# A change to a kernel

A Trainium2 kernel in raw Bass. Each change is traced through the code before it is run; then its result is given, and at the end why.

## The inputs

From the reference program:

~~~python
D_MODEL = 1024
BATCH = 1
SEQ = 256
DEPTH = 2
CHUNK = 64
SB_BLOCK = 128
EPS = 1e-6
GLA_HEADS = 4
GLA_HEAD_K = 64
GLA_HEAD_V = 128
GLA_DK = GLA_HEADS * GLA_HEAD_K
GLA_DV = GLA_HEADS * GLA_HEAD_V
GLA_GATE_RANK = 16
GLA_GATE_NORMALIZER = 16.0
SB_HEADS = 8
SB_HEAD_DIM = 64
SB_D = SB_HEADS * SB_HEAD_DIM
MIX_WIDTH = GLA_DV + SB_D
IN_WIDTH = 2 * GLA_DK + 2 * GLA_DV + GLA_GATE_RANK + 3 * SB_D
CONV_WIDTH = 31
D_FF = -(-8 * D_MODEL // (3 * 256)) * 256
N_EVEN = (DEPTH + 1) // 2
N_ODD = DEPTH // 2
DEPTH_2 = 1
GRID_W = 64
CTX_LEN = 256
MLA_HEADS = 4
MLA_Q_LORA = 256
MLA_KV_LORA = 128
MLA_NOPE = 128
MLA_ROPE = 64
MLA_V = 128
MLA_WIDTH = MLA_HEADS * MLA_V
ROPE_BASE = 10000.0
ATTN_BLOCK = 128
HG_HEADS = 4
HG_K = 128
HG_V = 64
HG_WIDTH = HG_HEADS * HG_V
HG_CHUNK = 64
FN_GROUPS = 4
FN_GROUP_DIM = 64
FN_WIDTH = FN_GROUPS * FN_GROUP_DIM
MIX_WIDTH_2 = MLA_WIDTH + HG_WIDTH + FN_WIDTH
FFN_HIDDEN = -(-8 * D_MODEL // (3 * 256)) * 256
O_CQ = 0
def setup_inputs(seed=0):
    out = dict(first_inputs(seed))
    for name, value in second_inputs(seed + 1).items():
        if name != "x":
            out[name + "_2"] = value
    return out
def setup_inputs(seed=0):
    import zlib
    import numpy as np
    out = dict(_drawn_inputs(seed))
    spreads = {}
    factors = {'hy_sb_q_norm': 4.834,
     'hy_sb_k_norm': 5.265,
     'cv_b_pw1': 5.537,
     'cv_b_dw': 2.832,
     'cv_ln_b': 5.964,
     'cv_b_pw2': 3.645,
     'ctx_2': 3.852,
     'b_mod_2': 2.721,
     'norm1_g_2': 8.0,
     'norm2_g_2': 16.706,
     'q_norm_g_2': 8.0,
     'kv_norm_g_2': 8.0,
     'hg_norm_g_2': 8.0}
    for name, (base, spread) in spreads.items():
        noise = np.random.default_rng([zlib.crc32(name.encode()), seed]).standard_normal(out[name].shape)
        drawn = base * np.exp(spread * noise) if base else spread * noise
        out[name] = __import__('jax').numpy.asarray(drawn.astype(out[name].dtype))
    for name, factor in factors.items():
        out[name] = (out[name] * factor).astype(out[name].dtype)
    return out
~~~

## The kernel

This version passes the check below. Parts that the changes do not touch are left out, as marked.

~~~python
from contextlib import ExitStack
import numpy as np
P = 128
D, T, KT = 1024, 256, 8
FT = 22
BLK = 16
UNIT = BLK * P
SLOTS, RAW_SLOTS = 3, 2
CHUNK = 64
TAPS = 31
ON_DVE = 1
TAPS_BY = (0, 3, 6, 11, 16, 21, 26, 31)
EPS = 1e-6
N_IN1, N_OUT, N_PW1, N_IN2 = 12, 4, 8, 11
N_FFN = 33
# ... lines 16 to 19 left out
U_FFN = [U_OUT1 + N_OUT, 0, 0]
U_PW1 = U_FFN[0] + N_FFN
U_PW2 = U_PW1 + N_PW1
# ... lines 23 to 49 left out
def program(nc, A):
# ... lines 51 to 54 left out
    with ExitStack() as ctx:
        sems = {}
        def S(name):
            if name not in sems:
                sems[name] = ctx.enter_context(nc.semaphore(name))
            return sems[name]
        base = -(-nc.sbuf_base // 64) * 64
        def at(name, kib, cols, dt=F32, parts=P):
            return nc.alloc_sbuf_tensor_at(name, [parts, cols], dt, offset=base + int(kib * 1024))
        raw = at("raw", 0, RAW_SLOTS * UNIT)[:, :].rearrange("p (s n) -> p s n", s=RAW_SLOTS)
        w_hi = at("w_hi", 16, SLOTS * UNIT, F32R)[:, :].rearrange("p (s n) -> p s n", s=SLOTS)
        w_lo = at("w_lo", 40, SLOTS * UNIT, F32R)[:, :].rearrange("p (s n) -> p s n", s=SLOTS)
# ... lines 67 to 72 stand in the diff
        h_lo = at("h_lo", 124, 4 * T, F32R)[:, :].rearrange("p (j f t) -> p j f t", j=2, f=2)
        RSK = at("RSK", 136.875, 2)[:, :]
        SG = at("SG", 128, 2 * T)[:, :].rearrange("p (f t) -> p f t", f=2)
        HF = at("HF", 130, 2 * T)[:, :].rearrange("p (f t) -> p f t", f=2)
        XT = at("XT", 112, 2 * D)[:, :].rearrange("p (t d) -> p t d", t=2)
        SSQ = SG[:, 0, 0:4]
        RS = at("RS", 132, T)[:, :]
# ... lines 80 to 95 left out
        PS = ctx.enter_context(nc.psum_tensor("PS", [P, 8, 512], F32))[:, :, :]
# ... lines 97 to 123 left out
        U4 = [at(f"U4{r}", kib, 4 * PACKT)[:, :].rearrange("p (g t) -> p g t", g=4)
              for r, kib in enumerate((120, 124.5, 104, 190))]
        PADT = T + 32
        CU = at("CU", 156, KT * PADT)[:, :].rearrange("p (k t) -> p k t", k=KT)
        PWR = at("PWR", 177, 4 * T)[:, :].rearrange("p (f t) -> p f t", f=2)
        SIG = at("SIG", 166, 2 * T)[:, :].rearrange("p (f t) -> p f t", f=2)
        CTX = at("CTX", 168, KT * T)[:, :].rearrange("p (k t) -> p k t", k=KT)
# ... lines 131 to 136 stand in the diff
        QQ = at("QQ", 128, 1024)[:, :]
        KC = at("KC", 172, 1024)[:, :]
        XO = at("XO", 176, 6 * T)[:, :].rearrange("p (n t) -> p n t", n=6)
        CKV = at("CKV", 182, 1024)[:, :].rearrange("p (n t) -> p n t", n=2)
        HI = at("HI", 186, 1024)[:, :].rearrange("p (s t n) -> p (s t) n", s=2, t=2)
        mlw = at("mlw", 140, N_MLW)[:, :]
# ... lines 143 to 195 left out
        def split_hi(act, u, slot, rslot, n):
            act.wait_ge(S(f"raw_loaded{rslot}"), n * 16)
            if not (isinstance(u, int) and u < SLOTS):
                act.wait_ge(S("unit_done"), u - (SLOTS - 1))
            nc.scalar.activation(w_hi[:, slot, :], raw[:, rslot, :], ACT.Copy).then_inc(S("hi_done"), 1)
        def split_lo(dve, u, slot, rslot):
            dve.wait_ge(S("hi_done"), u + 1)
            dve.tensor_tensor(w_lo[:, slot, :], raw[:, rslot, :], w_hi[:, slot, :].bitcast(F32),
                              ALU.subtract).then_inc(S("lo_done"), 1)
        def hi(act, u):
            if u < UNITS:
                split_hi(act, u, u % SLOTS, u % RAW_SLOTS, u // RAW_SLOTS + 1)
        def lo(dve, u):
            if u < UNITS:
                split_lo(dve, u, u % SLOTS, u % RAW_SLOTS)
        def split_mm(out, H, L, xh, xl, start, stop, **kw):
            nc.tensor.matmul(out, H, xh, start=start, stop=False, **kw)
            nc.tensor.matmul(out, H, xl, start=False, stop=False, **kw)
            return nc.tensor.matmul(out, L, xh, start=False, stop=stop, **kw)
        def idle_products(bank, n):
            for _ in range(n):
                nc.tensor.matmul(PS[:, bank, :], zero[:, 0:P], zero, start=True, stop=True)
        def wblk(slot, b):
            return w_hi[:, slot, b * P:(b + 1) * P], w_lo[:, slot, b * P:(b + 1) * P]
        def feature_unit(slot, outs, src, wait_k=None, middle=None, mixed=False):
            for nb in range(2):
                if nb == 1 and middle is not None:
                    middle()
                for k in range(KT):
                    if nb == 0 and wait_k is not None:
                        wait_k(k)
# ... lines 227 to 232 stand in the diff
                if k == 2 and after_two is not None:
                    after_two()
                blocks = [wblk(slot, nb * KT + k) for nb in range(2)]
                wait_hi(k)
                for nb, (H, L) in enumerate(blocks):
                    nc.tensor.matmul(outs[nb], H, a_hi[:, k, src, :], start=k == 0 and not (one_bank and nb), stop=False,
                                     skip_group_check=True)
                    nc.tensor.matmul(outs[nb], L, a_hi[:, k, src, :], start=False, stop=False, skip_group_check=True)
                wait_lo(k)
                for nb, (H, L) in enumerate(blocks):
                    last = nc.tensor.matmul(outs[nb], H, a_lo[:, k, src, :], start=False, stop=k == KT - 1,
                                            skip_group_check=True)
            return last
        def token_unit(slot, outs, wait_k=None, middle=None):
            for n, (s, t, out) in enumerate(outs):
                if n == 1 and middle is not None:
                    middle()
                for k in range(KT):
                    if n == 0 and wait_k is not None:
                        wait_k(k)
                    wh, wl = (w[:, slot, k * 256:(k + 1) * 256] for w in (w_hi, w_lo))
                    xh, xl = (a[:, k, s, t * P:(t + 1) * P] for a in (a_hi, a_lo))
                    nc.tensor.matmul(out, xh, wh, start=k == 0, stop=False)
                    nc.tensor.matmul(out, xl, wh, start=False, stop=False)
                    last = nc.tensor.matmul(out, xh, wl, start=False, stop=k == KT - 1)
            return last
# ... lines 259 to 266 left out
        HALF = {0: 0, 1: 0, 2: 0, 3: 0}
# ... lines 268 to 277 left out
        def norm_factor(act, n, after):
# ... lines 279 to 281 left out
            else:
                rs, ss = RS, PS[:, NORM_ROW.get(n, 6), 0:T]
            nc.scalar.activation(rs, ss, ACT.Ln, scale=1.0 / D, bias=prm_eps).then_inc(S("norm_ln"), 1)
            act.wait_ge(S("norm_ln"), n + 1)
            nc.scalar.activation(rs, rs, ACT.Exp, scale=-0.5).then_inc(S("norm_rs"), 1)
            if after:
                table(after)
        def norm_act(act, n, shift=None, split=True, before=None, after=None, meanwhile=None, units=None,
# ... lines 290 to 307 left out
            for j in range(4):
                if shift is None:
                    act.wait_ge(S("norm_hn"), 8 * NORM_HN[n] + 2 * j + 2)
                    nc.scalar.activation(a_hi[:, 2 * j:2 * j + 2, 0, :], HN[:, 2 * j:2 * j + 2, :], ACT.Copy)\
                        .then_inc(S("norm_hi"), 1)
                else:
                    for k in (2 * j, 2 * j + 1):
                        act.wait_ge(S("norm_hn"), 8 * NORM_HN[n] + k + 1)
                        nc.scalar.activation(a_hi[:, k, 0, :], HN[:, k, :], ACT.Identity, bias=shift(k))\
# ... lines 317 to 338 left out
        def ctx_hi(act, j):
            for k in (2 * j, 2 * j + 1):
                act.wait_ge(S("ctx_hn"), k + 1)
                i = nc.scalar.activation(a_hi[:, k, 1, :], HN[:, k, :], ACT.Identity, bias=MOD[:, k, 1:2])
            i.then_inc(S("ctx_hi_done"), 1)
        def ctx_lo(dve, j):
            dve.wait_ge(S("ctx_hi_done"), j + 1)
            for k in (2 * j, 2 * j + 1):
                i = dve.scalar_tensor_tensor(a_lo[:, k, 1, :], HN[:, k, :], MOD[:, k, 1:2],
                                             a_hi[:, k, 1, :].bitcast(F32), ALU.add, ALU.subtract)
            i.then_inc(S("act_lo"), 1)
        def folded_act(act, n, before=None, after=None, units=None, last=None):
# ... lines 351 to 353 left out
            for j in range(4):
# ... lines 355 to 357 left out
                for k in (2 * j, 2 * j + 1):
                    i = nc.scalar.activation(a_hi[:, k, HALF[n], :], X[:, k, :], ACT.Copy, scale=g[:, k:k + 1])
# ... lines 360 to 362 left out
            if last is not None:
                hi(act, last)
# ... lines 365 to 382 left out
        def wait_bank(eng, f, b):
            if b == 3:
                eng.wait_ge(S("unit_done"), U_FFN[f] + N_FFN)
# ... lines 386 to 424 left out
        def token_sums(pe, n, banks):
            row = NORM_ROW.get(n, 6)
            for b in banks:
                t, e = b // 2, b % 2
                if b == 0:
                    pe.wait_ge(S("norm_rs"), n)
# ... lines 431 to 457 left out
        def fold_squares(dve, n):
            for i, w in enumerate((4, 2, 1) if n else (4, 2)):
                first = i == 0
                dve.wait_ge(*((S("norm_sq"), 4 * n + 4) if first else (S("sq_folded"), SQ_FOLDS.get(n - 1, 0) + i)))
                dve.tensor_tensor(SQ[:, 0:w, :], SQ[:, 0:w, :], SQ[:, w:2 * w, :], ALU.add).then_inc(S("sq_folded"), 1)
        def fold_pair(dve, n):
            dve.wait_ge(S("norm_sq"), 4 * n + 2)
            dve.tensor_tensor(SQ[:, 0:2, :], SQ[:, 0:2, :], SQ[:, 2:4, :], ALU.add).then_inc(S("sq_folded"), 1)
        def norm_pe(pe, n):
            if n:
                pe.wait_ge(S("norm_rs"), n)
            pe.wait_ge(S("sq_folded"), SQ_FOLDS[n])
            tiles = (0, 1) if n == 0 else (0, 1, 4, 5, 6, 7)
            for k in tiles:
                if k in (4, 6):
                    pe.wait_ge(S("norm_sq"), 4 * n + k // 2 + 1)
                i = nc.tensor.matmul(PS[:, 6, 0:T], ones, SQ[:, k, :], start=k == 0, stop=k == tiles[-1],
                                     skip_group_check=True)
            i.then_inc(S("norm_ss"), 1)
        def norm_tokens_pe(pe, n):
            pe.wait_ge(S("norm_rs"), n)
# ... lines 479 to 482 left out
        def norm_dve(dve, n, gain, shift):
            dve.wait_ge(S("norm_rs"), n + 1)
            if n == 4:
                wait_laid(dve, 1, 3)
            def low(k):
                dve.wait_ge(S("norm_hi"), NORM_HI[n] + k + 1)
                dve.scalar_tensor_tensor(a_lo[:, k, 0, :], HN[:, k, :], shift(k), a_hi[:, k, 0, :].bitcast(F32),
                                         ALU.add, ALU.subtract).then_inc(S("act_lo"), 1)
# ... lines 491 to 524 left out
        def out_units_pe(pe, u0, event, update, src=0, sums=None):
            for j in range(N_OUT):
# ... lines 527 to 531 left out
                if j == 0 and event == "cv":
                    feature_unit_by_input(u % SLOTS, outs, src, lambda k: pe.wait_ge(S("cv_hi"), k // 2 + 1),
                                          lambda k: wait_act(pe, event, k), True).then_inc(S("unit_done"), 1)
                    continue
                feature_unit(u % SLOTS, outs, src, (lambda k: wait_act(pe, event, k)) if j == 0 else None)\
                    .then_inc(S("unit_done"), 1)
            if sums:
                norm_pe(pe, sums)
        PAIRS = FT // 2
# ... lines 541 to 545 left out
        def ffn_pe(pe, f, event, norm=None):
            u0 = U_FFN[f]
            src = HALF[norm] if norm else 0
            turns = (PAIRS - 1) // 2
            def gate_up(u, slot, part, bank, j, first=False, middle=None):
# ... lines 551 to 553 left out
                for t in range(2):
# ... lines 555 to 558 left out
                    for e in range(4):
# ... lines 560 to 566 left out
                        i = nc.tensor.matmul(out, a_lo[:, k, src, ts], wh, start=False, stop=k == KT - 1,
                                             skip_group_check=True)
                    if part == 1 and t == 0:
                        i.then_inc(S("gu_half"), 1)
                i.then_inc(S("unit_done"), 1)
            def gate_up_by_input(u, slot, part, bank):
                pe.wait_ge(S("lo_done"), u + 1)
                for e in range(4):
# ... lines 575 to 582 left out
                    for t in range(2):
                        out, ts = PS[:, bank + t, :], slice(t * P, (t + 1) * P)
                        i = nc.tensor.matmul(out, a_lo[:, k, 0, ts], wh, start=False, stop=k == KT - 1,
                                             skip_group_check=True)
                        if k == KT - 1 and t == 0:
                            i.then_inc(S("gu_half"), 1)
                i.then_inc(S("unit_done"), 1)
# ... lines 590 to 596 left out
            def down_tokens(u, slot, j, par_, parts=(0, 1)):
# ... lines 598 to 604 left out
                if 1 in parts:
                    i.then_inc(S("unit_done"), 1)
# ... lines 607 to 621 left out
            def down_ends():
                j, slot = PAIRS - 1, (u0 + N_FFN - 1) % SLOTS
# ... lines 624 to 637 left out
                earlier(1, 1).then_inc(S("unit_done"), 1)
# ... lines 639 to 642 left out
                final(1, 1).then_inc(S("unit_done"), 1)
            def turn(i, o, last=False, first=False):
                for r in range(2):
                    u, slot = u0 + 2 + 6 * o + 3 * r, (u0 + 2 + 3 * r) % SLOTS
                    j, par_ = i * 2 + (1 + r + 2 * o), (1 + r) % 2
                    bank = 4 + 2 * par_
# ... lines 649 to 666 left out
            if norm:
                pe.wait_ge(S("norm_rs"), norm + 1)
# ... lines 669 to 683 left out
        def ffn_act(act, f, folded=False, between=None):
            u0 = U_FFN[f]
            turns = (PAIRS - 1) // 2
            def gates(u, bank, j):
                for t in range(2):
                    if t == 0:
                        act.wait_ge(S("gu_half"), j + (f * PAIRS + 1))
                    else:
                        act.wait_ge(S("unit_done"), u + 1)
# ... lines 693 to 701 left out
            def scaled_hi(i, w, j):
                act.wait_ge(S("raw_scaled"), j + 1)
                act.wait_ge(S("unit_done"), i * 6 + w - (SLOTS - 1))
                nc.scalar.activation(w_hi[:, w % SLOTS, :], raw[:, w % RAW_SLOTS, :], ACT.Copy).then_inc(S("hi_done"), 1)
            def turn(i, o, meanwhile=None, last=False):
                for r in range(2):
                    v = u0 + 2 + 6 * o + 3 * r
                    j, par_ = i * 2 + (1 + r + 2 * o), (1 + r) % 2
                    bank = 4 + 2 * par_
# ... lines 711 to 717 left out
                    if f == 2 and last and r == 1:
# ... lines 719 to 721 left out
                    gates(i * 6 + (v + 1), bank, j)
                    ahead(i, v + 4)
            if f == 0:
                act.wait_ge(S("norm_rs"), 2)
# ... lines 726 to 729 left out
            else:
                hi(act, u0 + 2)
                hi(act, u0 + 3)
                if folded:
                    act.wait_ge(S("norm_rs"), 2 * f + 2)
# ... lines 735 to 743 left out
            turn(0, turns - 1, last=True)
# ... lines 745 to 751 left out
        def mod_rows(dve, op):
# ... lines 753 to 758 left out
            dve.tensor_tensor_reduce(out=MODJ, in0=modraw[:, n % 2, :], in1=CROW[:, c, :], scale=1.0, scalar=0.0,
                                     op0=ALU.mult, op1=ALU.add, accum_out=MOD[:, n, c:c + 1]).then_inc(S("mod_done"), 1)
        def ffn_dve(dve, f, folded=False, between=None, mods=None):
            u0 = U_FFN[f]
            turns = (PAIRS - 1) // 2
            def products(bank, j):
                for t in range(2):
                    dve.wait_ge(S("silu_done"), (j + f * PAIRS) * 2 + (t + 1))
                    if folded:
                        dve.scalar_tensor_tensor(HF[:, t, :], PS[:, bank + t, T:2 * T], RSK[:, t:t + 1], SG[:, t, :],
                                                 ALU.mult, ALU.mult).then_inc(S("hf_done"), 1)
                    else:
                        dve.tensor_tensor(HF[:, t, :], SG[:, t, :], PS[:, bank + t, T:2 * T], ALU.mult)\
                            .then_inc(S("hf_done"), 1)
            def hidden_lo(bank, j, par_):
                dve.wait_ge(S("h_hi_done"), j + (f * PAIRS + 1))
                dve.tensor_tensor(h_lo[:, par_].rearrange("p f t -> p (f t)"), PS[:, bank, :],
                                  h_hi[:, par_].rearrange("p f t -> p (f t)").bitcast(F32), ALU.subtract)\
                    .then_inc(S("h_lo_done"), 1)
            def ahead(i, w):
                if not (isinstance(i, int) and i * 6 + w >= UNITS):
                    split_lo(dve, i * 6 + w, w % SLOTS, w % RAW_SLOTS)
# ... lines 781 to 783 left out
            def scaled(i, w):
                dve.wait_ge(S(f"raw_loaded{w % RAW_SLOTS}"), (i * 3 + (w // RAW_SLOTS + 1)) * 16)
                both = raw[:, w % RAW_SLOTS, :].rearrange("p (f d) -> p f d", f=2)
                dve.tensor_tensor(both, both, G2R.unsqueeze(1).to_broadcast([P, 2, D]), ALU.mult).then_inc(S("raw_scaled"), 1)
            def turn(i, o, meanwhile=None, last=False):
                for r in range(2):
                    v = u0 + 2 + 6 * o + 3 * r
                    j, par_ = i * 2 + (1 + r + 2 * o), (1 + r) % 2
                    bank = 4 + 2 * par_
# ... lines 793 to 796 left out
                    hidden_lo(bank ^ 2, j - 1, 1 - par_)
# ... lines 798 to 800 left out
                    if f == 2 and last and r == 1:
                        scaled(i, v + 3)
                    ahead(i, v + 3)
                    products(bank, j)
                    if f < 2 and last and r == 1:
                        hidden_lo(bank, j, par_)
# ... lines 807 to 829 left out
            turn(0, turns - 1, last=True)
# ... lines 831 to 848 left out
                    token_copy(dve.tensor_copy, b).then_inc(S("xt_copied"), 1)
                norm_dve(dve, 4, lambda k: GSC[:, 0, k:k + 1], lambda k: MOD[:, k, 0:1])
                lo(dve, u0 + N_FFN + 1)
        epsc = at("epsc", 207.1875, 2)[:, :]
        prm_eps = epsc[:, 0:1]
        QK_BANK = (6, 6, 4, 5)
# ... lines 855 to 860 stand in the diff
        def half(e):
            return slice(64 * e, 64 * e + 64)
        GLA_MM = {"ranks": 1, "factors": 2, "gate": 3, "keys": 4, "updates": 5, "outputs": 6, "sums": 7}
        GLA_MM = {"ranks": 1, "factors": 2, "gate": 3, "keys": 4, "updates": 5, "outputs": 6, "sums": 7}
        block = ctx.enter_context(nc.Block())
        @block.sync
        def _(sp):
# ... lines 868 to 882 left out
            for u in range(RAW_SLOTS, UNITS):
                if U_PW1 + 4 + ON_DVE <= u < U_PW1 + 4 + KT:
                    packed(u - U_PW1 - 4)
# ... lines 886 to 893 left out
        def _(pe):
# ... lines 895 to 905 left out
            def factor_columns():
                pe.wait_ge(S("norm_rs"), 1)
                for t in range(2):
                    i = nc.tensor.matmul(PS[:, 7, t:t + 1], RS[0:1, t * P:(t + 1) * P], ones[0:1, 0:1], start=True,
                                         stop=True)
                i.then_inc(S("gla_mm"), 1)
            def in1_by_input(u, middle=None):
                outs = [PS[:, 4 + u, t * T:(t + 1) * T] for t in range(2)]
                for k in range(KT):
# ... lines 915 to 925 left out
                    for t, out in enumerate(outs):
                        xh, xl = (a[:, k, 0, t * P:(t + 1) * P] for a in (a_hi, a_lo))
                        nc.tensor.matmul(out, xh, wh, start=k == 0 and t == 0, stop=False, skip_group_check=True)
                        nc.tensor.matmul(out, xl, wh, start=False, stop=False, skip_group_check=True)
                        last = nc.tensor.matmul(out, xh, wl, start=False, stop=k == KT - 1, skip_group_check=True)
                last.then_inc(S("unit_done"), 1)
            def in1(u, middle=None):
# ... lines 933 to 936 left out
                if u in (6, 7):
                    last = token_unit(u % SLOTS, [(0, t, outs[t]) for t in range(2)], None, middle)
                else:
                    last = feature_unit(u % SLOTS, outs, 0, middle=middle)
                last.then_inc(S("unit_done"), 1)
            def qk_ss(j):
                pe.wait_ge(S("qk_sq"), j + 1)
                if j == 0:
                    pe.wait_ge(S("norm_rs"), 1)
# ... lines 946 to 999 left out
            def sb_z(g):
# ... lines 1001 to 1009 left out
                for e in range(2):
                    r, b = half(e), SB_BANK[g] + e
                    kT, qT = QKN[r, g * T:(g + 1) * T], QKN[r, 1024 + g * T:1024 + (g + 1) * T]
                    nc.tensor.matmul(PS[:, b, 0:256], kT[:, 0:P], qT, start=True, stop=False, skip_group_check=True)
                    i = nc.tensor.matmul(PS[:, b, 256:384], kT[:, P:T], qT[:, P:T], start=False, stop=False,
                                         skip_group_check=True)
                i.then_inc(S("sb_z"), 1)
            def sb_between(g):
                pe.wait_ge(S("sb_keep"), g + 1)
                for e in range(2):
                    nc.tensor.matmul(PS[:, SB_BANK[g] + e, 0:384], minus, SBM[:, g % 2, e, :], start=False, stop=False,
                                     skip_group_check=True)
                    i = nc.tensor.matmul(PS[:, SB_BANK[g] + e, 128:256], minus_all, SBM[:, g % 2, e, 256:384],
                                         start=False, stop=True, skip_group_check=True)
# ... lines 1024 to 1035 left out
            def out1(j, ks, blocks=range(2)):
# ... lines 1037 to 1040 left out
                for nb in blocks:
                    for k in ks:
                        wait_act(pe, "o1", k)
                        H, L = wblk(u % SLOTS, nb * KT + k)
                        i = split_mm(PS[:, b, nb * T:(nb + 1) * T], H, L, a_hi[:, k, 1, :], a_lo[:, k, 1, :],
                                     k + nb == 0, k == KT - 1, skip_group_check=True)
                if KT - 1 in ks:
                    i.then_inc(S("unit_done"), 1)
# ... lines 1049 to 1082 left out
                                             U4[k % 4][:, g, 4 * q:4 * q + T], start=q == 0, stop=q == 7)
                i.then_inc(S("conv_done"), 1)
            for j in range(N_PW1):
                u = U_PW1 + j
                pe.wait_ge(S("lo_done"), u + 1)
                if j >= 2:
# ... lines 1089 to 1100 stand in the diff
                    conv(j - 2)
            conv(6)
            for k in range(ON_DVE, KT - 1):
                pe.wait_ge(S("cv_read"), k + 1 - ON_DVE)
                nc.tensor.matmul(PS[:, 6, 0:T], ones, HN[:, k, :], start=k == ON_DVE, stop=False)
            pe.wait_ge(S("cv_tap"), ON_DVE * (TAPS + 1))
# ... lines 1107 to 1124 left out
            CTX_AHEAD = (2, KT)
            def context_products(nb, ks):
                pe.wait_ge(S("lo_done"), U_IN2 + 1)
                for k in ks:
                    wait_act(pe, "ctx", k)
                    H, L = wblk(U_IN2 % SLOTS, nb * KT + k)
                    split_mm(PS[:, nb, T:2 * T], H, L, a_hi[:, k, 1, :], a_lo[:, k, 1, :], k == 0, k == KT - 1,
                             skip_group_check=True)
            def first_in2_unit():
                for k in range(KT):
                    wait_hi_tile(pe, 4, k)
                    for nb in range(2):
                        H, L = wblk(U_IN2 % SLOTS, nb * KT + k)
                        src, out = (0, PS[:, nb, 0:T]) if k < CTX_AHEAD[nb] else \
                            (slice(0, 2), PS[:, nb, :].rearrange("p (s t) -> p s t", s=2))
                        nc.tensor.matmul(out, H, a_hi[:, k, src, :], start=False, stop=False, skip_group_check=True)
                        nc.tensor.matmul(out, L, a_hi[:, k, src, :], start=False, stop=False, skip_group_check=True)
                    wait_lo_tile(pe, "mix2", k)
                    for nb in range(2):
                        H, L = wblk(U_IN2 % SLOTS, nb * KT + k)
                        src, out = (0, PS[:, nb, 0:T]) if k < CTX_AHEAD[nb] else \
                            (slice(0, 2), PS[:, nb, :].rearrange("p (s t) -> p s t", s=2))
                        i = nc.tensor.matmul(out, H, a_lo[:, k, src, :], start=False, stop=k == KT - 1,
                                             skip_group_check=True)
# ... lines 1149 to 1177 left out
            for j in range(N_IN2):
# ... lines 1179 to 1189 left out
                if j == 0 or 3 <= j <= 6:
                    outs = [PS[:, b + nb, :].rearrange("p (s t) -> p s t", s=2) for nb in range(2)]
                    if j == 0:
                        i = first_in2_unit()
                    else:
                        i = feature_unit(u % SLOTS, outs, slice(0, 2))
                elif j == 7:
                    for s in range(2):
                        i = token_unit(u % SLOTS, [(s, t, PS[:, b + s, t * T:(t + 1) * T]) for t in range(2)])
# ... lines 1199 to 1201 left out
                else:
                    i = feature_unit(u % SLOTS, [PS[:, b, nb * T:(nb + 1) * T] for nb in range(2)], 0)
                i.then_inc(S("unit_done"), 1)
# ... lines 1205 to 1220 left out
            def ml_queries(blocks, b):
                for n, nb in enumerate(blocks):
                    for k in range(2):
                        i = nc.tensor.matmul(PS[:, b + n // 2, (n % 2) * T:(n % 2 + 1) * T],
                                             uq[:, k, nb * P:(nb + 1) * P], CQN[:, k, :], start=k == 0, stop=k == 1)
# ... lines 1226 to 1397 left out
            for m in MIX_ORDER[1]:
                pe.wait_ge(S("act_lo"), ACT_LO["o2"] + MIX_ORDER[1].index(m) + 1)
                for nb in range(2):
                    for k in (2 * m, 2 * m + 1):
                        H, L = wblk(U_OUT2 % SLOTS, nb * KT + k)
                        i = split_mm(PS[:, 4, nb * T:(nb + 1) * T], H, L, o_hi[:, k, :], o_lo[k // 4][:, k % 4, :],
                                     m == MIX_ORDER[1][0] and k % 2 + nb == 0, m == MIX_ORDER[1][-1] and k % 2 == 1,
                                     skip_group_check=True)
            i.then_inc(S("unit_done"), 1)
            for j in range(1, N_OUT):
# ... lines 1408 to 1410 left out
                feature_unit((U_OUT2 + j) % SLOTS, [PS[:, 4 + j % 2, nb * T:(nb + 1) * T] for nb in range(2)], 0,
                             mixed=True)\
                    .then_inc(S("unit_done"), 1)
# ... lines 1414 to 1418 left out
        def _(act):
# ... lines 1420 to 1425 left out
            def first_tiles(j):
                wait_x(act, 0, j)
                for k in (2 * j, 2 * j + 1):
                    i = nc.scalar.activation(a_hi[:, k, 0, :], X[:, k, :], ACT.Copy, scale=g[:, k:k + 1])
# ... lines 1430 to 1457 left out
            def copy_proj(u):
                act.wait_ge(S("unit_done"), u + 1)
# ... lines 1460 to 1513 left out
            act.wait_ge(S("gla_mm"), GLA_MM["sums"])
# ... lines 1515 to 1554 left out
            mix_split_act(act, 0, mix1_ready, (3,))
            folded_act(act, 1, after=SILU, units=U_OUT1, last=U_FFN[0] + 2)
            ffn_act(act, 0, True)
            token_folded_act(act, 2, 0, SIGMOID, U_PW1 + 2)
            def conv_read(k):
                act.wait_ge(S("conv_done"), k + 1 - ON_DVE)
# ... lines 1561 to 1566 stand in the diff
                nc.scalar.activation(SIG[:, j % 2, :], PWR[:, j % 2, T:2 * T], ACT.Sigmoid,
                                     bias=prm("bpw1", 8 + j)).then_inc(S("sig_done"), 1)
                if j:
                    hi(act, U_PW1 + j + 2)
                if j == 1:
                    ctx_squares(act)
# ... lines 1573 to 1590 left out
            nc.scalar.activation(RS, RS, ACT.Ln, bias=prm_eps).then_inc(S("ln_a"), 1)
            act.wait_ge(S("ln_a"), 3)
            nc.scalar.activation(RS, RS, ACT.Exp, scale=-0.5).then_inc(S("ln_a"), 1)
            table(SILU)
            for j in range(4):
# ... lines 1596 to 1600 left out
                nc.scalar.activation(a_hi[:, 2 * j:2 * j + 2, 1, :], SQ[:, 2 * j:2 * j + 2, :], ACT.Copy)\
# ... lines 1602 to 1614 left out
            for j in range(N_IN2):
# ... lines 1616 to 1639 left out
                act.wait_ge(S("unit_done"), u + 1)
                if j == 0:
                    i = nc.scalar.activation(CKV, PS[:, 0:2, :], ACT.Copy)
                elif j < 3:
                    i = nc.scalar.activation(QQ[:, (j - 1) * 512:j * 512], PS[:, b, :], ACT.Sigmoid)
                elif j < 7:
# ... lines 1646 to 1650 left out
                elif j == 7:
# ... lines 1652 to 1798 left out
        def _(dve):
# ... lines 1800 to 1829 left out
            dve.wait_ge(S("norm_rs"), 1)
            dve.wait_ge(S("gla_mm"), GLA_MM["ranks"])
            dve.tensor_tensor(GLR, PS[0:16, 3, 0:T], RS[0:16, :], ALU.mult).then_inc(S("glr_done"), 1)
            def copy_proj(u):
                dve.wait_ge(S("unit_done"), u + 1)
# ... lines 1835 to 1850 left out
            for a in range(2):
                dve.tensor_scalar(LA[:, a * T:(a + 1) * T], PS[:, 3, a * T:(a + 1) * T], prm("bgate", a), 0.0,
                                  ALU.add, ALU.min).then_inc(S("gate_read"), 1)
# ... lines 1854 to 1858 left out
            dve.tensor_tensor_scan(CUM, RESET, LA, 0.0, ALU.mult, ALU.add).then_inc(S("gla_step"), 1)
            dve.wait_ge(S("gla_step"), 2)
            cum = CUM.rearrange("p (m c) -> p m c", c=CHUNK)
            dve.tensor_tensor(KEND.rearrange("p (m c) -> p m c", c=CHUNK),
                              cum[:, :, CHUNK - 1:CHUNK].to_broadcast([P, 8, CHUNK]), cum, ALU.subtract)\
# ... lines 1864 to 1872 left out
            for n in range(4):
                for a in range(2):
# ... lines 1875 to 1877 left out
                    else:
                        dve.wait_ge(S("state_done"), 2 * n + a - 1)
                        dve.scalar_tensor_tensor(ST[:, n, a, :], ST[:, n - 1, a, :], DEC[:, a * 4 + n:a * 4 + n + 1], U,
                                                 ALU.mult, ALU.add).then_inc(S("state_done"), 1)
# ... lines 1882 to 1903 left out
            md = sbmask.rearrange("p (b n) -> p b n", b=3)[:, 0:3:2, :].unsqueeze(1).to_broadcast([P, 2, 2, P])
            def sb_keep(g):
# ... lines 1906 to 1909 left out
                dve.scalar_tensor_tensor(m, z, 0.0, l, ALU.max, ALU.add).then_inc(S("sb_v"), 1)
# ... lines 1911 to 1913 left out
            def sb_logs(g):
# ... lines 1915 to 1917 left out
                dve.scalar_tensor_tensor(SBZ[:, g % 3], PS[:, SB_BANK[g]:SB_BANK[g] + 2, 0:384], 0.0,
                                         SBBIAS.rearrange("p b n -> p (b n)").unsqueeze(1).to_broadcast([P, 2, 384]),
                                         ALU.min, ALU.add).then_inc(S("sb_lz2"), 1)
# ... lines 1921 to 1945 left out
            def residual_units(u0, add, norm=None, sums=None):
                if u0 != U_OUT1:
                    lo(dve, u0 + 2)
                for j in range(N_OUT):
                    dve.wait_ge(S("unit_done"), u0 + j + 1)
                    add(j)
                    if norm and j:
                        folded_lo(dve, norm, j - 1)
                    if sums and j == 2:
                        fold_pair(dve, sums)
                    if j < 2 or j < 3 and not sums:
                        lo(dve, u0 + j + 3)
                if sums:
# ... lines 1959 to 1962 left out
            def plain(j):
                ks = slice(2 * j, 2 * j + 2)
                dve.tensor_tensor(X[:, ks, :], X[:, ks, :], PS[:, OUT1_BANK[j], :].rearrange("p (k t) -> p k t", k=2),
                                  ALU.add).then_inc(S("x_updated"), 1)
# ... lines 1967 to 1971 left out
            def taps_laid(k):
                if k >= ON_DVE + 2:
                    dve.wait_ge(S("conv_done"), k - 1 - ON_DVE)
                dve.tensor_tensor(W4[:, k % 2].rearrange("p g q m -> p (g q) m"),
                                  cst[:, CST["diag"][0]:CST["diag"][0] + 32].unsqueeze(1).to_broadcast([P, 32, 32]),
                                  prm("wdw", 32 * k, 32).unsqueeze(2).to_broadcast([P, 32, 32]), ALU.mult)\
                    .then_inc(S("w4_built"), 1)
            def scaled(k):
                dve.wait_ge(S("unit_done"), U_PW1 + k + 1)
                if k == 0:
# ... lines 1982 to 1987 stand in the diff
            def gate(k):
                dve.wait_ge(S("sig_done"), k + 1)
                dve.scalar_tensor_tensor(CU[:, k, TAPS - 1:TAPS - 1 + T], PWR[:, k % 2, 0:T], prm("bpw1", k),
                                         SIG[:, k % 2, :], ALU.add, ALU.mult).then_inc(S("cu_done"), 1)
            def tap(n):
                k, j = n // TAPS, n % TAPS
                sums = (HN[:, k, :], SQ[:, 6 + k, :])
                out, moved, w = sums[j % 2], CU[:, k, j:j + T], prm("wdw", 32 * k + j)
                if j >= 2:
                    dve.wait_ge(S("cv_tap"), k * (TAPS + 1) + j - 1)
                    i = dve.scalar_tensor_tensor(out, moved, w, out, ALU.mult, ALU.add)
                elif j == 1:
                    i = dve.tensor_scalar(out, moved, w, None, ALU.mult)
                else:
                    dve.wait_ge(S("cu_done"), k + 1)
                    i = dve.tensor_scalar(out, moved, w, prm("bdw", k), ALU.mult, ALU.add)
                i.then_inc(S("cv_tap"), 1)
                if j == TAPS - 1:
                    dve.wait_ge(S("cv_tap"), (k + 1) * (TAPS + 1) - 1)
                    dve.tensor_tensor(sums[0], sums[0], sums[1], ALU.add).then_inc(S("cv_tap"), 1)
            lo(dve, U_PW1 + 2)
            for k in range(KT):
# ... lines 2010 to 2013 left out
                if k:
                    lo(dve, U_PW1 + k + 2)
# ... lines 2016 to 2020 left out
            def without(ks):
                dve.tensor_tensor(HN[:, ks, :], HN[:, ks, :], MU.unsqueeze(1).to_broadcast([P, ks.stop - ks.start, T]),
# ... lines 2023 to 2031 left out
            dve.tensor_tensor(RS, MU, MU, ALU.mult).then_inc(S("ln_d"), 1)
# ... lines 2033 to 2037 left out
            dve.scalar_tensor_tensor(RS, PS[:, 6, T:2 * T], 1.0 / D, RS, ALU.mult, ALU.subtract).then_inc(S("ln_d"), 1)
# ... lines 2039 to 2042 left out
            for k in range(KT):
                dve.scalar_tensor_tensor(HN[:, k, :], HN[:, k, :], prm("lng", k), RS, ALU.mult, ALU.mult)\
                    .then_inc(S("ln_d"), 1)
            for j in range(4):
                ks = slice(2 * j, 2 * j + 2)
                dve.wait_ge(S("cv_hi"), j + 1)
                dve.tensor_tensor(a_lo[:, ks, 1, :], SQ[:, ks, :], a_hi[:, ks, 1, :].bitcast(F32), ALU.subtract)\
                    .then_inc(S("act_lo"), 1)
            def biased(j):
                for e in range(2):
                    k = 2 * j + e
                    i = dve.scalar_tensor_tensor(X[:, k, :], PS[:, 4 + j % 2, e * T:(e + 1) * T], prm("bpw2", k),
                                                 X[:, k, :], ALU.add, ALU.add)
# ... lines 2056 to 2058 left out
            dve.tensor_tensor(MOD[:, 0:16, :], MOD[:, 0:16, :], prm("bmod", 0, 16).unsqueeze(2).to_broadcast([P, 16, 2]),
                              ALU.add).then_inc(S("modv"), 1)
            dve.wait_ge(S("modv"), 1)
            for n, c in enumerate((0, 1)):
                dve.scalar_tensor_tensor(GSC[:, n, :], MOD[:, 8:16, c], 1.0, prm("n1g", 0, 8), ALU.add, ALU.mult)\
# ... lines 2064 to 2072 left out
            dve.tensor_tensor(MOD[:, 16:48, 0], MOD[:, 16:48, 0], prm("bmod", 16, 32), ALU.add).then_inc(S("modv"), 1)
            dve.wait_ge(S("modv"), 4)
            dve.scalar_tensor_tensor(GSC[:, 2, :], MOD[:, 32:40, 0], 1.0, prm("n2g", 0, 8), ALU.add, ALU.mult)\
# ... lines 2076 to 2087 left out
            def hg_context(d):
                for h in range(4):
# ... lines 2090 to 2092 left out
                    i = dve.tensor_tensor_scan(f, f, ones[:, 0:1].to_broadcast([P, T]), 1.0, ALU.mult, ALU.mult)
# ... lines 2094 to 2098 left out
            def hg_copy(g):
# ... lines 2100 to 2103 left out
                mask = c2("lmask")[:, mi * 64:(mi + 1) * 64].bitcast(I32).unsqueeze(1).to_broadcast([P, 8, 64])
# ... lines 2105 to 2150 left out
            def hg_states(d, steps):
# ... lines 2152 to 2158 left out
                for c in steps:
# ... lines 2160 to 2165 left out
                    dve.tensor_tensor(dst, dst, PS[:, b, col:col + T], ALU.add).then_inc(S("hg_state"), 1)
# ... lines 2167 to 2177 left out
            dve.wait_ge(S("unit_done"), U_OUT2)
# ... lines 2179 to 2199 left out
            dve.tensor_tensor(QR, QR, QP, ALU.add).then_inc(S("rope"), 1)
# ... lines 2201 to 2274 left out
        def _(pool):
# ... lines 2276 to 2287 left out
            pool.wait_ge(S("unit_done"), U_OUT2)
# ... lines 2289 to 2325 left out
    after = (i[:, None] > i[None, :]).astype(np.float32)
    before = (i[:, None] < i[None, :]).astype(np.float32)
# ... lines 2328 to 2413 left out
~~~

## The check

Each version is built for the chip and then run in the instruction-level simulator with its race detector on. The run must end, and the outputs must be finite and agree with the reference within bounds. A version can fail by a data race, a semaphore race, a deadlock, NaN or inf, wrong values, a read of memory that it has not written, or a refusal by the build. The simulator fills memory that was never written with NaN and refuses most reads of bytes that still belong to an earlier tile.

## Change 1, to the kernel above

~~~diff
--- before.py
+++ after.py
@@ -67,6 +67,7 @@
         X = at("X", 64, KT * T)[:, :].rearrange("p (k t) -> p k t", k=KT)
         a_hi = at("a_hi", 72, KT * 2 * T, F32R)[:, :].rearrange("p (k s t) -> p k s t", k=KT, s=2)
         a_lo = at("a_lo", 88, KT * 2 * T, F32R)[:, :].rearrange("p (k s t) -> p k s t", k=KT, s=2)
+        a_both = at("a_both", 72, 2 * KT * 2 * T, F32R)[:, :].rearrange("p (w k s t) -> p w k s t", w=2, k=KT, s=2)
         SQ = at("SQ", 104, KT * T)[:, :].rearrange("p (k t) -> p k t", k=KT)
         HN = at("HN", 112, KT * T)[:, :].rearrange("p (k t) -> p k t", k=KT)
         h_hi = at("h_hi", 120, 4 * T, F32R)[:, :].rearrange("p (j f t) -> p j f t", j=2, f=2)
@@ -131,6 +132,7 @@
         SQC0 = at("SQC0", 201, 5 * T)[:, :].rearrange("p (k t) -> p k t", k=5)
         SQC1 = at("SQC1", 129, 3 * T)[:, :].rearrange("p (k t) -> p k t", k=3)
         MU = at("MU", 176, T)[:, :]
+        PWL = at("PWL", 194.5, 2 * T)[:, :]
         FG = at("FG", 156, 4096)[:, :].rearrange("p (s d h t) -> p s d h t", s=2, d=2, h=4)
         KG = at("KG", 104, 4096)[:, :].rearrange("p (s d h t) -> p s d h t", s=2, d=2, h=4)
         QG = at("QG", 120, 2048)[:, :].rearrange("p (d h t) -> p d h t", d=2, h=4)
@@ -227,6 +229,15 @@
                     H, L = wblk(slot, nb * KT + k)
                     xh, xl = (o_hi[:, k, :], o_lo[k // 4][:, k % 4, :]) if mixed else (a_hi[:, k, src, :], a_lo[:, k, src, :])
                     last = split_mm(outs[nb], H, L, xh, xl, k == 0, k == KT - 1)
+            return last
+        def feature_unit_wide(slot, bank, src):
+            for nb in range(2):
+                out = PS[:, bank + nb, :].rearrange("p (w t) -> p w t", w=2)
+                for k in range(KT):
+                    H, L = wblk(slot, nb * KT + k)
+                    nc.tensor.matmul(out, H, a_both[:, :, k, src, :], start=k == 0, stop=False, skip_group_check=True)
+                    last = nc.tensor.matmul(out[:, 0, :], L, a_both[:, 0, k, src, :], start=False, stop=k == KT - 1,
+                                            skip_group_check=True)
             return last
         def feature_unit_by_input(slot, outs, src, wait_hi, wait_lo, one_bank=False, after_two=None):
             for k in range(KT):
@@ -855,6 +866,9 @@
         HG_TILES = (2, 3, 0, 1)
         def hg_updated(d, n):
             return (7, T * (n // 2)) if n % 2 == d else (6, T)
+        WIDE_PW1 = range(2, 7)
+        def PW1_BANK(j):
+            return 6 - 2 * (j % 2)
         IN2_BANK = (0, 4, 5, 2, 0, 2, 0, 2, 4, 5, 4)
         def IN1_BANK(u):
             return u - 2 if u in (2, 3) else 4 + u % 2
@@ -1089,12 +1103,16 @@
                     pe.wait_ge(S("pw_done"), j - 1)
                 if 0 < j < 3:
                     pe.wait_ge(S("x_updated"), (0, 5, 8)[j])
+                if j == 2:
+                    pe.wait_ge(S("norm_rs"), 3)
                 outs = [PS[:, 4 + j % 2, g * T:(g + 1) * T] for g in range(2)]
                 if j == 0:
                     feature_unit_by_input(u % SLOTS, outs, 0, lambda k: pe.wait_ge(S("norm_hi"), 4 * 2 + k // 2 + 1),
                                           lambda k: wait_act(pe, "mix1", k), True,
                                           lambda: token_pairs(pe, 0, (2, 3))).then_inc(S("unit_done"), 1)
                     token_sums(pe, 2, (0, 2, 1, 3))
+                elif j in WIDE_PW1:
+                    feature_unit_wide(u % SLOTS, PW1_BANK(j), 0).then_inc(S("unit_done"), 1)
                 else:
                     feature_unit(u % SLOTS, outs, 0).then_inc(S("unit_done"), 1)
                 if j >= ON_DVE + 2:
@@ -1561,6 +1579,13 @@
                 nc.scalar.activation(HN[:, k, :], PS[:, k % 4, 0:T], ACT.Identity, bias=prm("bdw", k))\
                     .then_inc(S("cv_read"), 1)
             for j in range(N_PW1):
+                if j in WIDE_PW1:
+                    act.wait_ge(S("unit_done"), U_PW1 + j + 1)
+                    if j > 2:
+                        act.wait_ge(S("pw_sum"), j - 2)
+                    nc.scalar.activation(PWL.rearrange("p (a t) -> p a t", a=2),
+                                         PS[:, PW1_BANK(j):PW1_BANK(j) + 2, :].rearrange("p a (w t) -> p a w t", w=2)[:, :, 1, :],
+                                         ACT.Copy).then_inc(S("pw_low"), 1)
                 act.wait_ge(S("pw_done"), j + 1)
                 if j >= 2:
                     act.wait_ge(S("cu_done"), j - 1)
@@ -1982,6 +2007,16 @@
                     dve.wait_ge(S("norm_rs"), 3)
                 if k >= 2:
                     dve.wait_ge(S("cu_done"), k - 1)
+                if k in WIDE_PW1:
+                    wide = PS[:, PW1_BANK(k):PW1_BANK(k) + 2, :].rearrange("p a (w t) -> p a w t", w=2)[:, :, 0, :]
+                    sums = PWR[:, k % 2, :].rearrange("p (a t) -> p a t", a=2)
+                    dve.wait_ge(S("pw_low"), k - 1)
+                    dve.tensor_tensor(sums, wide, PWL.rearrange("p (a t) -> p a t", a=2), ALU.add)\
+                        .then_inc(S("pw_sum"), 1)
+                    dve.wait_ge(S("pw_sum"), k - 1)
+                    dve.tensor_tensor(sums, sums, RS.unsqueeze(1).to_broadcast([P, 2, T]), ALU.mult)\
+                        .then_inc(S("pw_done"), 1)
+                    return
                 dve.tensor_tensor(PWR[:, k % 2, :].rearrange("p (a t) -> p a t", a=2),
                                   PS[:, 4 + k % 2, :].rearrange("p (a t) -> p a t", a=2),
                                   RS.unsqueeze(1).to_broadcast([P, 2, T]), ALU.mult).then_inc(S("pw_done"), 1)
~~~

### Trace

1. Hunks in order.
- `a_both`: an F32R view at 72 KiB, shape [P, 2, 8, 2, 256].
- `PWL`: 512 fp32 columns at 194.5 KiB.
- `feature_unit_wide`: matmuls into banks `bank` and `bank + 1`, reading `a_both`.
- `WIDE_PW1 = range(2, 7)`, and `PW1_BANK(j) = 6 - 2*(j%2)`.
- PE loop: a wait on `norm_rs` 3 at j == 2, and the wide call for j = 2..6.
- ACT loop: waits on `unit_done` and `pw_sum`, then a copy of the w = 1 halves into `PWL`, incrementing `pw_low`.
- DVE `scaled`: wait on `pw_low`, add (increments `pw_sum`), wait on `pw_sum`, multiply (increments `pw_done`), return.

2. View bytes. `a_hi` takes 8·2·256·4 = 16384 bytes at 72 KiB, so `a_lo` at 88 KiB follows it exactly. `a_both[:, 0]` equals `a_hi` and `a_both[:, 1]` equals `a_lo`, both with inner order k, s, t. `a_both[:, :, k, 0, :]` is [128, 2, 256] with a step of 4096 elements, inside one partition's row. Both halves are written as F32R under the old names.

3. Are all `a_lo` tiles landed before the first wide read? Unit j = 0 waits `wait_act(pe, "mix1", k)` and `norm_hi` for every k, on the same PE queue, before j = 2. These waits stay ahead of the wide reads, so the new name adds no unguarded read.

4. Arithmetic of one wide unit. `out` is one bank seen as [P, 2, 256], 512 fp32, which is the limit of one matmul. At k = 0 `start` covers both halves: H·hi goes to w = 0 and H·lo to w = 1. L·hi then adds onto w = 0 with `start=False`, where the bits are set. The next k adds on both. The sum w0 + w1 is H·hi + H·lo + L·hi, the same three products as `split_mm`. Bank `bank + 1` gets its own start, and the Trainium skill's PSUM page confines the zero region to one bank.

5. The w = 1 half never receives `stop=True`. Does a read of it fail? The PSUM page states that `last_mm` has no observable effect. The group check is switched off by `skip_group_check=True` on both wide matmuls. The unfinished half therefore holds plain fp32 sums that ACT may read once `unit_done` has fired.

6. Banks by trip: j = 0 uses 4, j = 1 uses 5, j = 2 uses 6 and 7, j = 3 uses 4 and 5, j = 4 uses 6 and 7, j = 5 uses 4 and 5, j = 6 uses 6 and 7, j = 7 uses 5. PE waits `pw_done` j−1.
- j = 3 waits 2: the reads of j = 0 and j = 1 are finished, so banks 4 and 5 are free.
- j = 4 waits 3: `scaled(2)` multiplied after `pw_sum` 1, which followed `pw_low` 1, so both readers of 6 and 7 are finished.
- j = 5 waits 4, j = 6 waits 5, and j = 7 waits 6, which covers j = 5's reads of bank 5.

7. Does j = 2 overwrite the norm row? `norm_factor` reads `PS[:, NORM_ROW.get(n, 6), 0:T]`, probably bank 6 for n = 2. The new `pe.wait_ge(S("norm_rs"), 3)` is met by n = 2's Exp, which waits for the Ln that read the row. The `token_sums` feeding it are issued after j = 0, and ACT runs `token_folded_act(act, 2, ...)` before its PW1 loop, so this wait closes no cycle. The retained `x_updated` 8 wait at j = 2 also stands ahead.

8. Bank 6 after the loop: PE issues `PS[:, 6, 0:T]` sums with start, while j = 6 was read there. `conv(6)` precedes them and needs channel 6's gated data; `gate(6)` needs `sig_done` 7, and ACT's sigmoid needs `pw_done` 7. That chain puts j = 6's ACT and DVE reads first. The packing lines are left out, but the data flow demands it.

9. ACT against DVE in one bank: ACT reads w = 1 and DVE w = 0 of the same banks, which would collide if simultaneous. `dve.wait_ge(S("pw_low"), k - 1)` is 1 for k = 2, 2 for k = 3, 5 for k = 6, and ACT increments once per wide j. DVE starts after ACT's copy completes.

10. Reuse of `PWL`: ACT at j = 3 waits `pw_sum` 1, at j = 4 waits 2, at j = 6 waits 4, each the preceding add. DVE waits `pw_sum` k−1 between its two operations, covering the same-engine read-after-write that the Trainium skill's VectorE page warns of. `PWR[:, k % 2]` is guarded by `cu_done` k−1, still placed above the branch.

11. Can DVE and ACT now wait on each other? `scaled(j)` needs ACT's copy j, so ACT must finish iteration j−1: `pw_done` j, `cu_done` j−2, and `hi(U_PW1 + j + 1)`. DVE has issued `scaled(j-1)`, and `cu_done` j−1 is waited before `scaled(j)`'s add, so `gate(j-2)` is behind it. For j = 2, unit 2's high half comes from `token_folded_act(..., U_PW1 + 2)` and its low half from `lo(dve, U_PW1 + 2)`. Unit 3's come in trip 1 of each loop. A `conv_read` in ACT's trip j−1 of a convolution up to j−3 asks only for work that PE already did before unit j. Its exact place is left out, but the printed order shows no cycle.

12. `PWL` occupies 194.5 to 196.5 KiB. `U4[3]` begins at 190 KiB; the spacing 120 to 124.5 bounds such a tensor by 4.5 KiB, so it ends by 194.5. `SQC0` starts at 201. The other allocations are left out, so a hidden neighbour is the residual risk.

13. Operand legality: the DVE add has one PSUM and one SBUF input, and the ACT copy reads PSUM across two banks with fp32 output. `RS` broadcasts as before. All fit the engines' rules.

14. Forecast: no printed line fails. The riskiest new access is PE's write of banks 6 and 7 at j = 2 and 4, closed by `norm_rs` 3 and `pw_done` j−1; `PWL`'s hidden neighbours come next. A pass is expected.

Verdict before the run: it passes the check (chance of passing: 77 in 100).

### Result

The version read memory that it had not written, or went out of bounds.

~~~text
RuntimeError: Attempt to read data for sbuf tensor a_both_55 (id: 12) accessed memory that's potentially conflicting with
  - a_hi_53 (line 63, 
~~~

## Trying a fix

The message refuses a read of tensor `a_both_55` (id 12) because its bytes may conflict with `a_hi_53`; line 63 is the `return nc.alloc_sbuf_tensor_at` inside `at`. The text is cut there, so further names are unseen. The change's new `a_both = at(...)` allocates a third tensor at 72 KiB over the 16 KiB each of `a_hi` and `a_lo`. ACT and DVE write through those two names; `feature_unit_wide` then reads `a_both`, which wrote nothing, so the bytes still belong to the other tensors. Step 3's waits order the read but cannot change ownership. The repair must give writers and reader one tensor: allocate `a_both`, and make `a_hi` and `a_lo` its halves. Every existing use then follows. `PWL` is written and read under one name, without this slip.

~~~diff
--- before.py
+++ after.py
@@ -66,7 +66,6 @@
         w_lo = at("w_lo", 40, SLOTS * UNIT, F32R)[:, :].rearrange("p (s n) -> p s n", s=SLOTS)
         X = at("X", 64, KT * T)[:, :].rearrange("p (k t) -> p k t", k=KT)
-        a_hi = at("a_hi", 72, KT * 2 * T, F32R)[:, :].rearrange("p (k s t) -> p k s t", k=KT, s=2)
-        a_lo = at("a_lo", 88, KT * 2 * T, F32R)[:, :].rearrange("p (k s t) -> p k s t", k=KT, s=2)
         a_both = at("a_both", 72, 2 * KT * 2 * T, F32R)[:, :].rearrange("p (w k s t) -> p w k s t", w=2, k=KT, s=2)
+        a_hi, a_lo = a_both[:, 0], a_both[:, 1]
         SQ = at("SQ", 104, KT * T)[:, :].rearrange("p (k t) -> p k t", k=KT)
         HN = at("HN", 112, KT * T)[:, :].rearrange("p (k t) -> p k t", k=KT)
~~~

All writes through `a_hi` and `a_lo` now belong to `a_both`, so the wide read meets its own tensor. Addresses stay 72 and 88 KiB, the span still ends at 104 KiB, and each half keeps the order k, s, t. No semaphore count changes. The refusal may have hidden a second fault: a left-out tensor under `PWL` at 194.5 to 196.5 KiB, or a left-out user of bank 7. The printed waits look complete, so a pass is likelier. Chance of passing: 77 in 100.

The patched version passed the check.

The run confirms that the refusal is gone and that it hid no second fault in this check; the patched version was not run on a chip. The patch gives up no overlap and no part of the change: it renames the owner of the same bytes, so the program does what it did before and the check is satisfied. The printed lines show no other place to mend.

## Why change 1 failed

The deciding rule is in the check's text, which "refuses most reads of bytes that still belong to an earlier tile": ownership goes by the tensor that wrote, whatever the address or the semaphores say. Before the change, the printed reads that the wide unit replaces went through `a_hi` and `a_lo`, the names that wrote the data.

On a chip likely only the checker objects: by the code's offsets the addresses are identical, and the printed waits at j = 0 precede the wide reads on PE.

The trace in hindsight. Step 3 went wrong: "so the new name adds no unguarded read". It tested semaphore order and assumed that equal addresses make two tensor names interchangeable. Step 1 called `a_both` a view without noting that it views its own tensor, since `at` calls `nc.alloc_sbuf_tensor_at`, and not `a_hi` or `a_lo`. Step 2 had already noted that "Both halves are written as F32R under the old names" and closed nothing with it. The printed rule and the diff, which shows no write through `a_both`, gave the refusal before the run.

Step 14's "no printed line fails" is false: it ranked the PSUM writes and the hidden neighbours of `PWL` as the riskiest accesses and passed over this schedule-independent refusal. Step 12 infers the size of a `U4` tensor from the spacing 120 to 124.5, because the value of `PACKT` is not printed; the patched version leaves `PWL` there and passes, which supports its result in the simulator only. The arithmetic of steps 2, 4, 6, 9 and 10 recounts correctly.

To carry over. When a change adds a separately allocated tensor over the bytes of live ones, look for a write under the new name before its first read; if the data arrives only under the old names, this simulator refuses most such reads even when addresses and waits are right.
